# A change to a kernel

A Trainium2 kernel in Tile. Each change is traced through the code before it is run; then its result is given, and at the end why.

## The inputs

From the reference program:

~~~python
D_MODEL = 1024
BATCH = 1
SEQ = 256
DEPTH = 2
MLA_HEADS = 8
QK_NOPE = 64
QK_ROPE = 32
V_HEAD = 64
Q_LORA = 256
KV_LORA = 256
ROPE_THETA = 10000.0
ATTN_BLOCK = 128
SC_GROUPS = 8
SC_WIDTH = 512
SC_K = 3
CF_GROUPS = 8
CF_WIDTH = 512
CF_K = 31
GM_GROUPS = 4
GM_WIDTH = 512
GM_CHUNK = 128
N_BRANCH = 4
FFN_HIDDEN = -(-8 * D_MODEL // (3 * 256)) * 256
N_IN = Q_LORA + KV_LORA + QK_ROPE + 3 * SC_WIDTH + 2 * CF_WIDTH + 2 * GM_WIDTH + N_BRANCH * D_MODEL
EPS = 1e-6
CHUNK = 64
N_MEM = 256
NORM_EPS = 1e-6
NEG_INF = -1e30
RWKV_HEADS = 8
RWKV_HEAD_DIM = 64
RWKV_DIM = RWKV_HEADS * RWKV_HEAD_DIM
RWKV_DECAY_RANK = 64
RWKV_A_RANK = 64
RWKV_V_RANK = 32
RWKV_GATE_RANK = 128
RWKV_LNX_EPS = 1e-5 * RWKV_HEAD_DIM
RWKV_SIZES = (RWKV_DIM, RWKV_DIM, RWKV_DIM, RWKV_DECAY_RANK, RWKV_A_RANK, RWKV_GATE_RANK)
RWKV_COLS = sum(RWKV_SIZES)
DSA_HEADS = 8
DSA_HEAD_DIM = 64
DSA_DIM = DSA_HEADS * DSA_HEAD_DIM
IDX_HEADS = 8
IDX_DIM = 64
DSA_TOPK_MAX = 256
Q_BLOCK = 128
def setup_inputs(seed=0):
    out = dict(first_inputs(seed))
    for name, value in second_inputs(seed + 1).items():
        if name != "x":
            out[name + "_2"] = value
    return out
def setup_inputs(seed=0):
    import zlib
    import numpy as np
    out = dict(_drawn_inputs(seed))
    spreads = {}
    factors = {'mla_q_norm': 7.928,
     'mla_kv_norm': 5.704,
     'cf_conv_b': 2.674,
     'cf_ln_b': 4.345,
     'gm_ln_b': 3.812,
     'gm_bs': 5.0,
     'gate_b': 4.464,
     'norm_mix_2': 5.937,
     'rwkv_w2_2': 25.582,
     'rwkv_a0_2': 8.0,
     'rwkv_v0_2': 3.642,
     'rwkv_kk_2': 64.0,
     'rwkv_ka_2': 8.0,
     'rwkv_lnx_g_2': 64.0,
     'rwkv_lnx_b_2': 64.0,
     'dsa_q_norm_2': 55.007,
     'dsa_k_norm_2': 58.519,
     'idx_k_norm_2': 50.946,
     'norm_mem_2': 34.821,
     'mem_tok_norm_2': 31.7,
     'mem_q_norm_2': 33.262,
     'mem_k_norm_2': 33.202,
     'norm_ffn_2': 37.293,
     'moe_bias_2': 58.528,
     'rwkv_w0_2': 3.644}
    for name, (base, spread) in spreads.items():
        noise = np.random.default_rng([zlib.crc32(name.encode()), seed]).standard_normal(out[name].shape)
        drawn = base * np.exp(spread * noise) if base else spread * noise
        out[name] = jnp.asarray(drawn.astype(out[name].dtype))
    for name, factor in factors.items():
        out[name] = (out[name] * factor).astype(out[name].dtype)
    return out
~~~

## The kernel

This version passes the check below. Parts that the changes do not touch are left out, as marked.

~~~python
import math
from collections import deque
from contextlib import ExitStack
import numpy as np
import concourse.bass as bass
import concourse.tile as tile
from concourse import mybir
F32 = mybir.dt.float32
F32R = mybir.dt.float32r
I32 = mybir.dt.int32
AF = mybir.ActivationFunctionType
OP = mybir.AluOpType
AX = mybir.AxisListType
PSUM = bass.MemoryType.PSUM
# ... lines 15 to 35 left out
OPOST = ('p00 g00 p01 r0 g01 u00 q00 u01 q01 g10 s0 p10 n00 n01 T0 h00 l00 p11 r1 h01 l01 g11 F0 '
         'u10 q10 u11 q11 s1 n10 n11 T1 h10 l10 h11 l11 F1')
OADD = ('u00 q00 u01 q01 s0 u10 n00 n01 T0 h00 l00 h01 l01 F0 '
        'q10 u11 q11 s1 n10 n11 T1 h10 l10 h11 l11 F1')
OADDM = 'u00 q00 u01 q01 s0 u10 q10 n00 u11 n01 q11 s1 T0 h00 l00 h01 n10 l01 n11 T1 h10 l10 h11 l11'
ONEW = 'q00 q01 s0 n00 n01 T0 h00 l00 h01 l01 F0 q10 q11 s1 n10 n11 T1 h10 l10 h11 l11 F1'
TF, TM, TE = 6, 5, 4
RORD = (12, 13, 4, 5, 6, 7, 0, 1, 2, 3, 8, 9, 10, 11)
SC1 = ('ccckcchhchhhhhhvxvxvvacssassaxxssasassaassusuuuurggguggagggg'
# ... lines 45 to 53 stand in the diff
_PFM_SPEC = [('mixpre', 8), ('ffnpre', 8), ('qkvn', 4), ('scw', 12), ('cfw', 124), ('cfb', 4), ('cflg', 4),
             ('cflb', 4), ('gateb', 32),
             ('mix2', 8), ('mem2', 8), ('memtok', 8), ('ffn2', 8), ('mu', 14), ('a0', 4), ('kk', 4), ('ka', 4),
             ('rk', 4), ('v0', 4), ('mqn', 1), ('mkn', 1)]
_o = 0
# ... lines 59 to 63 left out
CST = {}
# ... lines 65 to 72 left out
_CS2_SPEC = [('amask', 512), ('bo', 128), ('l16', 128), ('mu', 16), ('cum', 256), ('hsel', 2)]
# ... lines 74 to 113 left out
def pack(inp):
# ... lines 115 to 123 left out
        row = dict(mixpre=_fm(z['norm_mix_pre'][l]), ffnpre=_fm(z['norm_ffn_pre'][l]),
                   qkvn=np.concatenate([_fm(z['mla_q_norm'][l]), _fm(z['mla_kv_norm'][l])], 1),
                   scw=np.concatenate([_fm(z['sc_conv_w'][l][k]) for k in range(3)], 1),
                   cfw=np.concatenate([_fm(z['cf_conv_w'][l][k]) for k in range(31)], 1),
                   cfb=_fm(z['cf_conv_b'][l]), cflg=_fm(z['cf_ln_g'][l]), cflb=_fm(z['cf_ln_b'][l]),
                   gateb=_fm(z['gate_b'][l].reshape(-1)),
# ... lines 130 to 133 left out
        pf.append(np.concatenate([row[n] for n, _ in _PFM_SPEC], 1))
    d['pfm'] = np.stack(pf)
    d['gnorm'] = np.stack([z[n] for n in GN], 1)
    a1, c1, s1, g1, u1, v1, gt, uq, ukv, ob, ou, fi, fo, fa = [[] for _ in range(14)]
    first = lambda w: _as(w[:, :512].reshape(1024, 2, 2, 128).transpose(0, 2, 1, 3).reshape(1024, 512), 2)
    for l in range(2):
# ... lines 140 to 143 left out
        pair = lambda a, b: _ws(np.stack([a.reshape(1024, 4, 128), b.reshape(1024, 4, 128)], 2).reshape(1024, 1024), 128)
# ... lines 145 to 155 left out
        ob.append(np.stack([_ws(z[m][l], 256) for m in ('w_o_mla', 'w_o_sc', 'w_o_cf', 'w_o_gm')]))
# ... lines 157 to 207 left out
def build(tc, A, out, stages=None, dbg=None):
# ... lines 209 to 211 left out
    with ctx:
        mk = lambda n, b, **k: ctx.enter_context(tc.tile_pool(name=n, bufs=b, **k))
        cp = mk("cp", 1, side="right")
# ... lines 215 to 217 left out
        scr = mk("scr", 3, side="right")
# ... lines 219 to 224 left out
        def psum(name="ps"):
            return ps.tile([128, 512], F32, name=name, tag="ps")
        def pmm(name="pm"):
# ... lines 228 to 230 left out
        def tiny(w=8, name="tiny"):
            return st.tile([128, w], F32, name=name, tag="t%d" % w)
# ... lines 233 to 235 left out
        gn0 = cp.tile([128, 1024], F32, name="gn", tag="gn")
# ... lines 237 to 239 left out
        C = lambda n: cst[:, CST[n][0]:CST[n][0] + CST[n][1]]
# ... lines 241 to 254 left out
        def wload(src, n, pl=None, parts=None):
# ... lines 256 to 283 left out
        def split(h, l, src, scale=None):
# ... lines 285 to 332 left out
            gains.append(cp.tile([128, 1024], F32, name="gn", tag="gn"))
            nc.sync.dma_start(gains[-1], A['gnorm'][l, GN.index(n):GN.index(n) + 1].to_broadcast([128, 1024]))
        def norm_x(first=None, free=0, order=None):
            u = pend.pop() if pend else dict(step={}, order=ONEW, xn=None, close=lambda: None)
            gn = gains.pop()
# ... lines 338 to 361 left out
            step = dict(u['step'], q=square, s=stat, n=scale, T=turn, h=high, l=low,
                        F=(lambda t: first(t, (hh, hl))) if first else lambda t: None)
            E_ = mybir.EngineType
# ... lines 365 to 373 left out
        def head(jobs, ahead):
            pz = [[pmm(nm)[:, :n] for t in range(2)] for nm, n, _ in jobs]
            todo = []
# ... lines 377 to 381 left out
            got = []
# ... lines 383 to 404 left out
        def tables():
            with tc.tile_pool(name="tabs", bufs=1) as tp:
# ... lines 407 to 439 left out
        def post_norm(po, grow, close):
# ... lines 441 to 450 left out
            def update(t, n):
                xc = xt[:, t, HALF[n]]
                dve.scalar_tensor_tensor(xc, pn[:, t, HALF[n]], r[t], xc, op0=OP.mult, op1=OP.add)
# ... lines 454 to 474 left out
        def mix1(l):
# ... lines 476 to 492 left out
            o_ = PFM['cflg'][0]
# ... lines 494 to 540 left out
            def heads():
# ... lines 542 to 584 left out
            ya = br_tiles("ya")
# ... lines 586 to 779 left out
            gens = dict(c=conv_in(), h=heads(), k=rope_keys(), x=scores(), a=attend(), v=gate_v(), s=short_conv(), u=gate_u(), n=conf_norm(),
# ... lines 781 to 794 left out
            flat = lambda v_: v_.rearrange('p a b -> p (a b)')
# ... lines 796 to 799 left out
        def ffn_core(wa, wi, wo, nt, ahead):
# ... lines 801 to 804 left out
            with tc.tile_pool(name="ff", bufs=1) as fp:
# ... lines 806 to 829 left out
        def ffn1(l):
            es, grow = ExitStack(), []
            def opened():
                grow.append(es.enter_context(tc.tile_pool(name="fg", bufs=1)).tile([128, 1024], F32, name="grow2"))
                def ahead():
                    nc.sync.dma_start(grow[0], A['gpost'][l, 1:2].to_broadcast([128, 1024]))
# ... lines 836 to 839 left out
        def as_512(src, h, ngr=4, n=512, pn="pz", gs=None, pz=None, tail=1):
            pz = pz or [pmm(pn) for t in range(2)]
            kt = 8 // ngr
            gs = list(gs or range(ngr))
            for part in [[g] for g in gs[:-tail]] + [gs[-tail:]]:
                ws = [sub3(wload(src[g], kt * n), kt) for g in part]
# ... lines 846 to 848 left out
                for t, g, k4 in order:
                    k, c, w = g * kt + k4, slice(t * 128, (t + 1) * 128), ws[g - part[0]]
                    mm3(pz[t][:, :n], (h[0][:, k, c], h[1][:, k, c]), (w[0][:, k4], w[1][:, k4]), k == 0, k == 7)
            return pz
        def add_x(po, defer=False):
            def update(t, n):
                dve.tensor_tensor(xt[:, t, HALF[n]], xt[:, t, HALF[n]], po[t][n], op=OP.add)
            pend.append(dict(step=dict(u=update), xn=None, close=lambda: None, order=OADD))
            if not defer:
                settle()
        def heads_rstd(src, nh, d):
            q = scr.tile([128, 512], F32, name="hsq", tag="s512")[:, :nh * d]
            act.activation(q, src, AF.Square)
            ss = tiny(8, "hss")[:, :nh]
            dve.tensor_reduce(ss, q.rearrange("p (h d) -> p h d", h=nh), axis=AX.X, op=OP.add)
            return rstd(ss, nh, 1.0 / d, 1e-6)
        vfirst = cp.tile([128, 4, 256], F32, name="vfirst")
        def mix2(l):
            part, rest = head([("pk2", 200, [(A['w2k'][l, g], 4) for g in range(2)]),
                               ("pq2", 512, [(A['w2i'][l, g], 2) for g in range(4)])], 5)
            h = norm_x(part)
            with tc.tile_pool(name="r1", bufs=1) as rp, tc.tile_pool(name="ry", bufs=1, side="right") as yp:
                q4 = lambda nm, tg, sh=(4, 256), dt=F32: rp.tile([128] + list(sh), dt, name=nm, tag="q" + tg)
# ... lines 872 to 880 stand in the diff
                if l:
                    v1t = rp.tile([128, 4, 32], F32, name="v1t", tag="sg")
                    nc.sync.dma_start(v1t, A['rv1'])
                    v2t = a2t[0:32]
                    nc.sync.dma_start(v2t, A['rv2'])
                omu = rp.tile([128, 14], F32, name="omu")
                dve.tensor_scalar(omu, G(l, 'mu'), -1.0, 1.0, op0=OP.mult, op1=OP.add)
                ha = rp.tile([128, 8], F32, name="ha")
                o_ = PFM['a0'][0]
                dve.tensor_scalar(ha[:, 0:4], pfms[l][:, o_:o_ + 4], 0.5, None, op0=OP.mult)
                dve.tensor_scalar(ha[:, 4:8], G(l, 'ka'), 0.5, None, op0=OP.mult)
                oka = rp.tile([128, 4], F32, name="oka")
                dve.tensor_scalar(oka, G(l, 'ka'), -0.5, 1.0, op0=OP.mult, op1=OP.add)
                ybh = yp.tile([128, 4, 256], F32R, name="ybh")
                ybl = yp.tile([128, 4, 256], F32R, name="ybl")
                dp_cm = tc.tile_pool(name="dsa", bufs=1)
                dp = dp_cm.__enter__()
                gr = dp.tile([128, 3, 64], F32, name="gr")
                nc.sync.dma_start(gr, A['dng'][l:l + 1].to_broadcast([128, 3, 64]))
                tab = dp.tile([128, 3, 2, 2, 64], F32, name="tab")
                for gi in range(3):
                    for t in range(2):
                        dve.tensor_tensor(tab[:, gi, t].rearrange("p c (a b) -> p c a b", a=2),
                                          t2[:, t, :, None, :].to_broadcast([128, 2, 2, 32]),
                                          gr[:, gi].rearrange("p (a b) -> p a b", a=2)[:, None].to_broadcast([128, 2, 2, 32]),
# ... lines 906 to 912 left out
                db_cm = tc.tile_pool(name="dsb", bufs=2)
# ... lines 914 to 916 left out
                def rope(o, x, ta, tb, nh):
                    m = db.tile([128, 2, 512], F32, name="rm", tag="p4")
                    a = m[:, 0, :nh * 64].rearrange("p (h d) -> p h d", h=nh)
                    b = m[:, 1, :nh * 64].rearrange("p (h d) -> p h d", h=nh)
                    dve.tensor_tensor(a, x, ta, op=OP.mult)
                    dve.tensor_tensor(b, x, tb, op=OP.mult)
# ... lines 923 to 929 stand in the diff
                    act.activation(gt[:, n], p, AF.Tanh, scale=0.5)
                def branch(b, gt, y, jn, pl=None):
                    w = sub3(wload(A['w2b'][l, b, jn], 1024), 4)
                    p = bank2("pb", pl or pmm)
                    for i in range(2):
# ... lines 935 to 942 stand in the diff
                def keys(pk):
                    kd = db.tile([128, 2, 2, 2, 64], F32, name="kd", tag="ro")
                    for t in range(2):
                        r = heads_rstd(pk[t][:, 0:128], 2, 64)
                        kn = scr.tile([128, 2, 128], F32, name="kn", tag="s256")[:, :, :64]
                        dve.tensor_tensor(kn, pk[t][:, 0:128].rearrange("p (a b) -> p a b", a=2),
                                          r[:, :, None].to_broadcast([128, 2, 64]), op=OP.mult)
                        rope(kd[:, t, :, 0], kn, tab[:, 1:3, t, 0], tab[:, 1:3, t, 1], 2)
                        dve.tensor_copy(kd[:, t, :, 1], kd[:, t, :, 0])
                        act.activation(vd[:, t], pk[t][:, None, 128:192].to_broadcast([128, 2, 64]), AF.Copy)
                        dve.tensor_scalar(iw[:, t], pk[t][:, 192:200], 0.125 * 8 ** -0.5, None, op0=OP.mult)
                    p = psum("pT")
# ... lines 955 to 959 left out
                def queries(t, pq, dT, tables):
                    ro = db.tile([128, 8, 64], F32, name="ro", tag="ro")
                    if tables is None:
                        m_ = db.tile([128, 2, 512], F32, name="rm", tag="p4")
                        for cs in range(2):
                            dve.tensor_tensor(m_[:, cs].rearrange("p (h a d) -> p (h a) d", h=8, a=2),
                                              pq[t].rearrange("p (h d) -> p h d", h=16),
                                              t2[:, t, cs:cs + 1].to_broadcast([128, 16, 32]), op=OP.mult)
                        ma, mb = [m_[:, cs].rearrange("p (h d) -> p h d", h=8) for cs in range(2)]
                        dve.tensor_tensor(ro[:, :, 0:32], ma[:, :, 0:32], mb[:, :, 32:64], op=OP.subtract)
                        dve.tensor_tensor(ro[:, :, 32:64], ma[:, :, 32:64], mb[:, :, 0:32], op=OP.add)
                    else:
                        rope(ro, pq[t].rearrange("p (h d) -> p h d", h=8), tab[:, 0, t, 0:1].to_broadcast([128, 8, 64]),
                             tab[:, 0, t, 1:2].to_broadcast([128, 8, 64]), 8)
                        r = heads_rstd(pq[t], 8, 64)
                        dve.tensor_scalar(rq[:, t], r, 0.125, None, op0=OP.mult)
                    p = psum("pT")
# ... lines 977 to 980 left out
                def par_banks(nm, nk):
                    return [psum(nm).rearrange("p (a b) -> p a b", a=2)[:, :, :nk] for i in range(2)]
                def scores(t, g, bias):
# ... lines 984 to 989 left out
                    pp_ = par_banks("psx", nk)
                    for jj in range(2):
                        for i in range(2):
                            r_ = slice(i * 64, (i + 1) * 64)
# ... lines 994 to 1006 left out
                def attend(t):
                    nk = 128 * (t + 1)
                    sco = db.tile([128, 256], F32, name="sco")[:, :nk]
                    for jj in range(2):
                        pp_ = par_banks("pix", nk)
                        for j in range(2):
                            for i in range(2):
                                r_ = slice(i * 64, (i + 1) * 64)
# ... lines 1015 to 1034 left out
                    for g in range(2):
# ... lines 1036 to 1048 left out
                        for i in range(2):
                            r_ = slice(i * 64, (i + 1) * 64)
                            o_ = (r_, slice(2 * g, 2 * g + 2), slice(t * 128, (t + 1) * 128))
# ... lines 1052 to 1063 left out
                        dve.scalar_tensor_tensor(o[:, 1:256], p[:, 0:255], G(l, 'mu', n), o[:, 1:256],
                                                 op0=OP.mult, op1=OP.add)
# ... lines 1066 to 1068 left out
                AR = rp.tile([128, 4, 2, 2, 128], F32, name="AR")
                En = q4("En", "E")
                dl = rp.tile([128, 4], F32, name="dl")
                Pe = rp.tile([128, 4], F32, name="Pe")
# ... lines 1073 to 1109 left out
                got = {}
# ... lines 1111 to 1113 left out
                def prepare():
# ... lines 1115 to 1138 left out
                    av = q4("av", "F")
# ... lines 1140 to 1165 left out
                    for f in range(4):
# ... lines 1167 to 1171 left out
                        dve.tensor_tensor(av[:, f], av[:, f], En[:, f], op=OP.mult)
                        dve.tensor_tensor(En[:, f], En[:, f], kT[:, f], op=OP.mult)
                    dump('AR', AR)
                    dump('bt', av)
                    dump('kt', En)
                    dump('vT', vT)
                    Vt, BK = q4("Vt", "B", (2, 512)), q4("BK", "G", (2, 512))
                    got.update(Vt=Vt, BK=BK, av=av, bon=bon)
                    for src, dsts in ((vT, (Vt[:, 0], Vt[:, 1])), (av, (BK[:, 0],)), (En, (BK[:, 1],))):
                        for t, o in enumerate(dsts):
                            p = pmm("pT")
                            for f in range(4):
                                pe.transpose(p[:, f * 128:(f + 1) * 128], src[:, f, t * 128:(t + 1) * 128], ident)
                            act.activation(o, p, AF.Copy)
                            yield
                    sg = got['sg'] = rp.tile([128, 256], F32, name="sg", tag="sg")
# ... lines 1188 to 1195 left out
                gens = dict(a=attend(0), b=attend(1), r=project(RORD), c=cumulate(), d=once(decay), k=once(key_norms),
                            p=prepare(), q=once(queries, 0, pq, qT2, tab), s=once(queries, 1, pq, qT2, tab))
                def run(script):
                    for c_ in script:
                        if c_ == 'G':
                            fill(1)
                        elif c_ != ' ':
                            next(gens[c_])
                run(SCR[0])
                db_cm.__exit__(None, None, None)
                dp_cm.__exit__(None, None, None)
                dump('ybh2', ybh.bitcast(F32))
                run(SCR[1])
                with tc.tile_pool(name="r2", bufs=1) as r2:
# ... lines 1210 to 1216 stand in the diff
                    Vt, BK, av, bon, sg = [got[n] for n in ('Vt', 'BK', 'av', 'bon', 'sg')]
                    def products(t):
                        LG = got['LG%d' % t] = q4("LG%d" % t, "AD"[t], (8, 128))
                        pool.memset(LG, 0.0)
# ... lines 1221 to 1246 stand in the diff
                            dve.tensor_tensor(ld, ld, mu[:, None, :].to_broadcast([128, 4, 16]), op=OP.add)
# ... lines 1248 to 1283 stand in the diff
                        for g in range(2):
                            p = psum("pm1")
                            for i in range(4):
                                pe.matmul(p[:, i * 128:(i + 1) * 128], lms[g][:, i], T[:, 4 * g + i], start=True, stop=True)
                            m1 = scr.tile([128, 4, 128], F32, name="m1s", tag="s512")
# ... lines 1289 to 1291 left out
                        for g in range(2):
                            m1 = m1s[g]
                            p1, p2 = psum("pdT"), psum("pdY")
                            for i in range(4):
                                pe.matmul(p1[:, i * 128:(i + 1) * 128], Y[:, 4 * g + i], m1[:, i], start=True, stop=True)
                            for i in range(4):
                                pe.matmul(p2[:, i * 128:(i + 1) * 128], m1[:, i], Y[:, 4 * g + i], start=True, stop=True)
                            dve.tensor_tensor(f2(T[:, hg(g)]), f2(T[:, hg(g)]), p1, op=OP.add)
                            dve.tensor_tensor(f2(Y[:, hg(g)]), f2(Y[:, hg(g)]), p2, op=OP.add)
                        yield
                        for w_ in (32, 64):
                            v4 = lambda t_, r: t_[r, :4 * w_].rearrange("p (a b) -> p a b", a=4)
                            m1s = []
                            for g in range(2):
                                m1 = scr.tile([128, 4, 64], F32, name="m1w", tag="s256")
                                m1s.append(m1)
                                for j in range(64 // w_):
                                    e_, o_ = slice(2 * j * w_, (2 * j + 1) * w_), slice((2 * j + 1) * w_, (2 * j + 2) * w_)
                                    p = psum("pm1")
                                    for i in range(4):
                                        pe.matmul(p[o_, i * w_:(i + 1) * w_], LG[e_, 4 * g + i, o_], T[e_, 4 * g + i, e_],
                                                  start=True, stop=True)
                                    act.activation(m1[o_, :, :w_], v4(p, o_), AF.Copy)
                            yield
                            for g in range(2):
                                m1 = m1s[g]
                                for j in range(64 // w_):
                                    e_, o_ = slice(2 * j * w_, (2 * j + 1) * w_), slice((2 * j + 1) * w_, (2 * j + 2) * w_)
                                    if w_ == 32 and j == 0:
                                        p1 = psum("pdT")
                                        for i in range(4):
                                            pe.matmul(p1[o_, i * w_:(i + 1) * w_], Y[o_, 4 * g + i, o_], m1[o_, i, :w_],
                                                      start=True, stop=True)
                                        act.activation(T[o_, hg(g), e_], v4(p1, o_), AF.Copy)
                                    p2 = psum("pdY")
                                    for i in range(4):
                                        pe.matmul(p2[e_, i * w_:(i + 1) * w_], m1[o_, i, :w_], Y[o_, 4 * g + i, o_],
# ... lines 1329 to 1383 stand in the diff
                        sq = scr.tile([128, 512], F32, name="sqy", tag="s512")
                        act.activation(sq, y, AF.Square)
                        v8 = lambda t_: t_.rearrange("p (h d) -> p h d", h=8)
                        va = tiny(8, "va")
                        dve.tensor_reduce(va, v8(sq), axis=AX.X, op=OP.add)
                        r = rstd(va, 8, 1.0 / 64, 64e-5)
                        dve.tensor_tensor(v8(y), v8(y), r[:, :, None].to_broadcast([128, 8, 64]), op=OP.mult)
                        dve.tensor_tensor(y, y, lnx[:, 0], op=OP.mult)
                        dve.tensor_tensor(y, y, bv[:, t], op=OP.add)
                        pg = psum("pgt")
# ... lines 1394 to 1396 left out
                        p = psum("pT")
                        for i in range(4):
                            pe.transpose(p[:, i * 128:(i + 1) * 128], y[:, i * 128:(i + 1) * 128], ident)
                        if not ya:
                            ya.extend([q4("ya2h", "A", dt=F32R), q4("ya2l", "H", dt=F32R)])
# ... lines 1402 to 1414 stand in the diff
                        pool.tensor_tensor(bv[:, t], bv[:, t], lnx[:, 1], op=OP.add)
                    run(SCR[4])
                    fill(20)
                for c_, g_ in gens.items():
# ... lines 1419 to 1427 stand in the diff
                    split(mh[0][:, 2 * j:2 * j + 2], mh[1][:, 2 * j:2 * j + 2], m[:, 2 * j:2 * j + 2], 0.5)
                po = as_1024(A['w2o'][l], 8, mh, 2)
                ctx2.__exit__(None, None, None)
                add_x(po)
        def mem(l):
            with tc.tile_pool(name="mm", bufs=1) as mp, tc.tile_pool(name="mmb", bufs=2) as mb:
# ... lines 1434 to 1442 left out
                def headsT(pq, gcol, o, scale):
                    for t in range(2):
                        qn = scr.tile([128, 4, 128], F32, name="qn", tag="s512")
                        if scale:
                            r = heads_rstd(pq[t], 4, 128)
                            dve.tensor_tensor(qn, pq[t].rearrange("p (h d) -> p h d", h=4),
                                              r[:, :, None].to_broadcast([128, 4, 128]), op=OP.mult)
                        else:
                            act.activation(qn.rearrange("p h d -> p (h d)"), pq[t], AF.Copy)
                        p = psum("pT")
# ... lines 1453 to 1523 left out
        def moe(h):
            with tc.tile_pool(name="xl", bufs=1) as xl, tc.tile_pool(name="xp", bufs=1) as xp, \
                    tc.tile_pool(name="xb", bufs=1) as xb, tc.tile_pool(name="xw", bufs=9) as xw:
# ... lines 1527 to 1569 left out
                gt, sel = sm("gt"), sm("sel")
# ... lines 1571 to 1601 left out
                def experts(base):
# ... lines 1603 to 1645 left out
                    for e2 in range(4):
                        if e2:
                            he = gather(e2)
                        for ei in range(2):
# ... lines 1650 to 1653 left out
                            for c in range(3):
# ... lines 1655 to 1658 left out
                                for gu in range(2):
                                    p = pmm("pgu")[:, :n]
                                    for kg in range(4):
                                        src = A['xg'][e, c, gu, kg] if c < 2 else A['xg2'][e, gu, kg]
# ... lines 1663 to 1674 left out
                                fs = slice(c * 4, c * 4 + n // 128)
                                split(fT[0][:, fs].rearrange("p a b -> p (a b)"),
                                      fT[1][:, fs].rearrange("p a b -> p (a b)"), p[:, :n])
                            py = [pmm("py") for n in range(2)]
                            for k in range(11):
                                w = wload(A['xd'][e, k], 1024, alt())
                                for n in range(2):
                                    ns = slice(n * 512, (n + 1) * 512)
                                    mm3(py[n], (fT[0][:, k], fT[1][:, k]), (w[0][:, ns], w[1][:, ns]), k == 0, k == 10)
                            yh = (xb.tile([128, 1024], F32R, name="yyh", tag="yyh", bufs=1),
                                  xb.tile([128, 1024], F32R, name="yyl", tag="yyl", bufs=1))
                            for n in range(2):
                                ns = slice(n * 512, (n + 1) * 512)
                                split(yh[0][:, ns], yh[1][:, ns], py[n], gs[:, e:e + 1])
                            for t in range(2):
                                for n in range(2):
                                    ns = slice(n * 512, (n + 1) * 512)
                                    p = psum("pcb")
# ... lines 1693 to 1705 left out
        settle()
        for t in range(2):
            for n in range(2):
                ns = slice(n * 512, (n + 1) * 512)
                nc.sync.dma_start(out[t * 128:(t + 1) * 128, ns], xt[:, t, ns])
# ... lines 1711 to 1717 stand in the diff
        aps[name] = nc.dram_tensor(f"in_{name}_dram", a.shape, mybir.dt.from_np(a.dtype), kind="ExternalInput").ap()
    o = nc.dram_tensor("out_0_dram", (1, 256, 1024), F32, kind="ExternalOutput").ap()
    with tile.TileContext(nc) as tc:
        build(tc, aps, o[0])
    r = _run(nc, [arrays], core_ids=[0])
    return r.results[0]["out_0_dram"]
~~~

## The check

Each version is built for the chip and then run in the instruction-level simulator with its race detector on. The run must end, and the outputs must be finite and agree with the reference within bounds. A version can fail by a data race, a semaphore race, a deadlock, NaN or inf, wrong values, a read of memory that it has not written, or a refusal by the build. The simulator fills memory that was never written with NaN and refuses most reads of bytes that still belong to an earlier tile. Tile gives a tile its slot at its first write; tiles of one tag take their slots in the order in which the code first writes them, while other ready work may be reordered; a deadlock over slots is found when the kernel is built.

## Change 1, to the kernel above

~~~diff
--- before.py
+++ after.py
@@ -45,9 +45,9 @@
        'gggggggcggggggggggggggggggngggngngggggggggg')
 SCR = ['GarrqsbrrrarrrGadaarccarccakrbGrbrbbrGbpb',
        'pppGpppGGpppppp',
-       'uuGuuGwwwwvvvv',
-       'iGxxxxjGG',
-       'eeeeeeGeGyyyfyfffffGfzGzzmGnmGGn']
+       'uuGuuvvGvvwwwwxxxx',
+       'iyG',
+       'eGfefefGefefGeGfefyyGyzyzzzGmzGmnGGGn']
 def _fm(v):
     return v.reshape(-1, 128).T
 PFM = {}
@@ -872,9 +872,9 @@
                 c2 = rp.tile([128, 258], F32, name="c2")
                 nc.sync.dma_start(c2, A['cst2'][:, CS2['cum'][0]:CS2['cum'][0] + 258])
                 cum, hsel = c2[:, :256], c2[:, 256:258]
-                w2t = rp.tile([65, 512], F32, name="w2t")
+                w2t = rp.tile([128, 512], F32, name="w2t", tag="w2t")[0:65]
                 nc.sync.dma_start(w2t, A['rw2'][l])
-                a2t = rp.tile([128, 512], F32, name="a2t")
+                a2t = rp.tile([128, 512], F32, name="a2t", tag="a2t")
                 nc.sync.dma_start(a2t[64:128], A['ra2'][l])
                 g2t = rp.tile([128, 512], F32, name="g2t")
                 nc.sync.dma_start(g2t, A['rg2'][l])
@@ -923,7 +923,12 @@
                     dve.tensor_tensor(o[:, :, 0:32], a[:, :, 0:32], b[:, :, 32:64], op=OP.subtract)
                     dve.tensor_tensor(o[:, :, 32:64], a[:, :, 32:64], b[:, :, 0:32], op=OP.add)
                 m = hp.tile([128, 8, 256], F32, name="merged2", tag="x8")
-                gt0 = rp.tile([128, 8, 256], F32, name="gt0")
+                big = lambda nm: rp.tile([128, 4096], F32, name=nm, tag="big")
+                gts = []
+                def gt0():
+                    if not gts:
+                        gts.append(big("gt0")[:, :2048].rearrange("p (a b) -> p a b", a=8))
+                    return gts[0]
                 def gate(b, gt, n):
                     p = pmm("pg")[:, :256]
                     ws_tile(p, sub3(wload(A['w2g'][l, b * 8 + n], 1024), 8), h, 8)
@@ -935,8 +940,9 @@
                         ws_tile(p[:, i], w, y, 4, i)
                     js = slice(jn * 2, jn * 2 + 2)
                     dve.scalar_tensor_tensor(gt[:, js], gt[:, js], 1.0, p, op0=OP.add, op1=OP.mult)
-                todo = deque([lambda b=b, gt=gt, n=n: gate(b, gt, n) for b, gt in ((1, m), (0, gt0)) for n in range(8)] +
-                             [lambda jn=jn: branch(1, m, (ybh, ybl), jn) for jn in range(4)])
+                todo = deque([lambda n=n: gate(1, m, n) for n in range(8)] +
+                             [lambda jn=jn: branch(1, m, (ybh, ybl), jn) for jn in range(4)] +
+                             [lambda n=n: gate(0, gt0(), n) for n in range(8)])
                 def fill(n):
                     for _ in range(min(n, len(todo))):
                         todo.popleft()()
@@ -1210,7 +1216,8 @@
                     ck = r2.tile([128, 784], F32, name="ck")
                     nc.sync.dma_start(ck, A['cst2'][:, :784])
                     ami, bo, l16, mu = ck[:, :512].bitcast(I32), ck[:, 512:640], ck[:, 640:768], ck[:, 768:784]
-                    S = r2.tile([128, 4, 64], F32, name="S")
+                    S = r2.tile([128, 4, 128], F32, name="S")
+                    pool.memset(S, 0.0)
                     f2 = lambda v_: v_.rearrange("p a b -> p (a b)")
                     bo3 = bo.rearrange("p (b n) -> p b n", b=8)
                     hg = lambda g: slice(4 * g, 4 * g + 4)
@@ -1221,26 +1228,30 @@
                         Abs = got['Ab%d' % t] = []
                         c = slice(t * 128, (t + 1) * 128)
                         for g in range(2):
-                            r_ = slice(g * 64, (g + 1) * 64)
                             Ab = r2.tile([128, 4, 384], F32, name="Ab%d%d" % (t, g))
                             pool.memset(Ab, 0.0)
                             Abs.append(Ab)
-                            for i in range(4):
-                                p = psum("pA")
-                                rhs = AR[r_, i, t].rearrange("p a b -> p (a b)")
-                                pe.matmul(p[:, 0:256], av[r_, i, c], rhs, start=True, stop=True)
-                                pe.matmul(p[:, 256:512], En[r_, i, c], rhs, start=True, stop=True)
-                                dve.copy_predicated(LG[:, 4 * g + i], ami[:, 0:128], p[:, 0:128])
-                                dve.copy_predicated(Ab[:, i], ami[:, 128:512], p[:, 128:512])
-                                if i % 2:
-                                    yield
+                        for i in range(4):
+                            pp_ = [psum("pA") for g in range(2)]
+                            for o_, src in ((0, av), (256, En)):
+                                for g in range(2):
+                                    r_ = slice(g * 64, (g + 1) * 64)
+                                    pe.matmul(pp_[g][:, o_:o_ + 256], src[r_, i, c], AR[r_, i, t].rearrange("p a b -> p (a b)"),
+                                              start=True, stop=True)
+                            for g in range(2):
+                                dve.copy_predicated(LG[:, 4 * g + i], ami[:, 0:128], pp_[g][:, 0:128])
+                                dve.copy_predicated(Abs[g][:, i], ami[:, 128:512], pp_[g][:, 128:512])
+                            yield
+                    B2 = []
                     def blocks(t):
                         LG = got['LG%d' % t]
                         LD = r2.tile([128, 8, 16], F32, name="LD", bufs=2)
-                        Bb = got['Bb%d' % t] = r2.tile([128, 8, 16, 16], F32, name="Bb", tag="Bb")
+                        if not t:
+                            B2.append(big("B2"))
+                        Bb = B2[0][:, t * 2048:(t + 1) * 2048].rearrange("p (a b c) -> p a b c", a=8, b=16)
                         for g in range(2):
                             W = scr.tile([128, 4, 8, 16], F32, name="W", tag="s512")
-                            dve.tensor_tensor(W.rearrange("p h b n -> p h (b n)"), LG[:, hg(g)],
+                            pool.tensor_tensor(W.rearrange("p h b n -> p h (b n)"), LG[:, hg(g)],
                                               bo[:, None, :].to_broadcast([128, 4, 128]), op=OP.mult)
                             ld = LD[:, hg(g)]
                             dve.tensor_reduce(ld, W.rearrange("p h b n -> p h n b"), axis=AX.X, op=OP.add)
@@ -1248,36 +1259,37 @@
                             for i in range(2):
                                 h2 = slice(4 * g + 2 * i, 4 * g + 2 * i + 2)
                                 E_ = scr.tile([128, 2, 16, 16], F32, name="E_", tag="s512")
-                                dve.tensor_tensor(E_, LD[:, h2, None, :].to_broadcast([128, 2, 16, 16]),
+                                (pool if i else dve).tensor_tensor(E_, LD[:, h2, None, :].to_broadcast([128, 2, 16, 16]),
                                                   mu[:, None, :, None].to_broadcast([128, 2, 16, 16]), op=OP.mult)
                                 p = psum("pE")
                                 pe.matmul(p, bo, E_.rearrange("p a b c -> p (a b c)"), start=True, stop=True)
                                 act.activation(Bb[:, h2].rearrange("p a b c -> p (a b c)"), p, AF.Copy)
                                 yield
-                    def inverse16(t):
-                        Bb = got['Bb%d' % t]
-                        V = got['V%d' % t] = r2.tile([128, 8, 16], F32, name="V", bufs=2)
-                        dve.tensor_copy(V, mu[:, None, :].to_broadcast([128, 8, 16]))
-                        BT = Bb.rearrange("p h u n -> p h n u")
+                    V = r2.tile([128, 16, 16], F32, name="V")
+                    def inverse16():
+                        dve.tensor_copy(V, mu[:, None, :].to_broadcast([128, 16, 16]))
+                        BT = B2[0].rearrange("p (h u n) -> p h n u", h=16, u=16)
                         for n in range(1, 16):
-                            q = r2.tile([128, 8, 16], F32, name="q", bufs=2)
+                            q = r2.tile([128, 16, 16], F32, name="q", bufs=2)
                             dve.tensor_tensor(q[:, :, :n + 1], V[:, :, :n + 1], BT[:, :, n, :n + 1], op=OP.mult)
                             dve.tensor_reduce(V[:, :, n], q[:, :, :n + 1], axis=AX.X, op=OP.add)
                         yield
                     def doubling(t):
-                        LG, V = got['LG%d' % t], got['V%d' % t]
-                        Y, T = q4("Y%d" % t, "HE"[t], (8, 128)), q4("T%d" % t, "C", (8, 128))
+                        LG = got['LG%d' % t]
+                        Y = q4("Y%d" % t, "HE"[t], (8, 128))
+                        T = cp.tile([128, 8, 128], F32, name="T1", tag="gn") if t else q4("T0", "C", (8, 128))
                         got['Y%d' % t] = Y
                         lms, m1s = [], []
                         for g in range(2):
                             dve.tensor_tensor(Y[:, hg(g)].rearrange("p h (b n) -> p h b n", b=8),
-                                              V[:, hg(g), None, :].to_broadcast([128, 4, 8, 16]),
+                                              V[:, 8 * t + 4 * g:8 * t + 4 * g + 4, None, :].to_broadcast([128, 4, 8, 16]),
                                               bo3[:, None].to_broadcast([128, 4, 8, 16]), op=OP.mult)
                             p = psum("pT")
                             for i in range(4):
                                 pe.transpose(p[:, i * 128:(i + 1) * 128], Y[:, 4 * g + i], ident)
                             act.activation(f2(T[:, hg(g)]), p, AF.Copy)
-                            lm = scr.tile([128, 4, 128], F32, name="lm", tag="s512")
+                            o_ = t * 2048 + g * 512
+                            lm = B2[0][:, o_:o_ + 512].rearrange("p (a b) -> p a b", a=4)
                             pool.tensor_tensor(lm, LG[:, hg(g)], l16[:, None, :].to_broadcast([128, 4, 128]), op=OP.mult)
                             lms.append(lm)
                         yield
@@ -1329,55 +1341,63 @@
                                                   start=True, stop=True)
                                     dve.tensor_copy(Y[e_, hg(g), o_], v4(p2, e_))
                             yield
-                    hcs = [[(f, slice((2 * f + g) * 64, (2 * f + g + 1) * 64),
-                             slice(g * 256 + f * 64, g * 256 + (f + 1) * 64)) for f in range(4)] for g in range(2)]
                     yy = []
                     def chunk(t):
-                        Y, Ab = got['Y%d' % t], got['Ab%d' % t]
-                        R = scr.tile([128, 512], F32, name="R", tag="s512")
-                        U = scr.tile([128, 512], F32, name="U", tag="s512")
-                        for g in range(2):
-                            r_, gc = slice(g * 64, (g + 1) * 64), slice(g * 256, (g + 1) * 256)
-                            p = psum("pR")
-                            for f, hc, ic in hcs[g]:
-                                pe.matmul(p[:, ic], Ab[g][:, f, 128:256], Vt[:, t, hc], start=True, stop=not t)
-                                if t:
-                                    pe.matmul(p[:, ic], AR[r_, f, t, 0], S[r_, f], start=False, stop=True)
-                            (act.copy if g else dve.tensor_copy)(R[:, gc], p[:, gc])
-                        yield
+                        Ab = got['Ab%d' % t]
+                        R = rp.tile([128, 512], F32, name="R", tag="w2t")
+                        U = rp.tile([128, 512], F32, name="U", tag="a2t")
+                        heads = [(f, g, slice((2 * f + g) * 64, (2 * f + g + 1) * 64)) for f in range(4) for g in range(2)]
+                        two = [slice(f * 128, (f + 1) * 128) for f in range(4)]
+                        def own(p, o_):
+                            for k, (f, g, hc) in enumerate(heads):
+                                pe.matmul(p[:, hc], Ab[g][:, f, o_:o_ + 128], Vt[:, t, hc], start=k == 0, stop=False,
+                                          skip_group_check=True)
+                        def state(p, e):
+                            for f in range(4):
+                                pe.matmul(p[:, two[f]], AR[:, f, t, e], S[:, f], start=False, stop=f == 3, skip_group_check=True)
+                        def halves(o, p):
+                            dve.tensor_copy(o[:, 0:256], p[:, 0:256])
+                            act.copy(o[:, 256:512], p[:, 256:512])
+                        p = psum("pR")
+                        own(p, 128)
+                        if t:
+                            yield
+                            state(p, 0)
+                        halves(R, p)
+                        yield
+                        if t:
+                            pY = psum("pY")
+                            own(pY, 256)
+                            state(pY, 1)
+                            yield
                         p = psum("pU")
-                        for g in range(2):
-                            gc = slice(g * 256, (g + 1) * 256)
-                            for f, hc, ic in hcs[g]:
-                                pe.matmul(p[:, ic], Y[:, 4 * g + f], R[:, ic], start=True, stop=True)
-                            (act.copy if g else dve.tensor_copy)(U[:, gc], p[:, gc])
-                        yield
+                        for f, g, hc in heads:
+                            pe.matmul(p[:, hc], got['Y%d' % t][:, 4 * g + f], R[:, hc], start=True, stop=True)
+                        halves(U, p)
                         if t == 0:
                             p = psum("pSn")
+                            for f in range(4):
+                                pe.matmul(p[:, two[f]], BK[:, 1, two[f]], Vt[:, 0, two[f]], start=f == 0, stop=False, skip_group_check=True)
+                            yield
+                            pY = psum("pY")
+                            own(pY, 256)
+                            yield
+                            for f in range(4):
+                                pe.matmul(p[:, two[f]], BK[:, 0, two[f]], U[:, two[f]], start=False, stop=f == 3, skip_group_check=True)
                             for g in range(2):
-                                r_, gc = slice(g * 64, (g + 1) * 64), slice(g * 256, (g + 1) * 256)
-                                for f, hc, ic in hcs[g]:
-                                    pe.matmul(p[r_, ic], BK[:, 1, hc], Vt[:, 0, hc], start=True, stop=False)
-                                    pe.matmul(p[r_, ic], BK[:, 0, hc], U[:, ic], start=False, stop=True)
-                                dve.tensor_tensor(S[r_], p[r_, gc].rearrange("p (f v) -> p f v", f=4),
+                                r_ = slice(g * 64, (g + 1) * 64)
+                                dve.tensor_tensor(S[r_, :, r_], p[r_].rearrange("p (f c) -> p f c", f=4)[:, :, r_],
                                                   Pe[r_, :, None].to_broadcast([64, 4, 64]), op=OP.mult)
                             yy.append(q4("yy", "G", (2, 512)))
-                            yield
-                        y = yy[0][:, t]
-                        y4 = y.rearrange("p (f e v) -> p f e v", f=4, e=2)
-                        for g in range(2):
-                            r_, gc = slice(g * 64, (g + 1) * 64), slice(g * 256, (g + 1) * 256)
-                            p = psum("pY")
-                            for f, hc, ic in hcs[g]:
-                                pe.matmul(p[:, ic], Ab[g][:, f, 256:384], Vt[:, t, hc], start=True, stop=False)
-                                if t:
-                                    pe.matmul(p[:, ic], AR[r_, f, t, 1], S[r_, f], start=False, stop=False)
-                                pe.matmul(p[:, ic], Ab[g][:, f, 0:128], U[:, ic], start=False, stop=True)
-                            p3 = p[:, gc].rearrange("p (f v) -> p f v", f=4)
-                            mean = tiny(4, "mean")
-                            dve.tensor_reduce(mean, p3, axis=AX.X, op=OP.add)
-                            dve.tensor_scalar(mean, mean, 1.0 / 64, None, op0=OP.mult)
-                            dve.tensor_tensor(y4[:, :, g], p3, mean[:, :, None].to_broadcast([128, 4, 64]), op=OP.subtract)
+                        yield
+                        for k, (f, g, hc) in enumerate(heads):
+                            pe.matmul(pY[:, hc], Ab[g][:, f, 0:128], U[:, hc], start=False, stop=k == 7, skip_group_check=True)
+                        p3 = pY.rearrange("p (h v) -> p h v", h=8)
+                        mean = tiny(8, "mean")
+                        dve.tensor_reduce(mean, p3, axis=AX.X, op=OP.add)
+                        dve.tensor_scalar(mean, mean, 1.0 / 64, None, op0=OP.mult)
+                        dve.tensor_tensor(yy[0][:, t].rearrange("p (h v) -> p h v", h=8), p3,
+                                          mean[:, :, None].to_broadcast([128, 8, 64]), op=OP.subtract)
                         yield
                     def finish(t):
                         y, c = yy[0][:, t], slice(t * 128, (t + 1) * 128)
@@ -1402,13 +1422,13 @@
                         split(ya[0][:, :, c], ya[1][:, :, c], p.rearrange("p (a b) -> p a b", a=4))
                         yield
                     ya = []
-                    gens.update(u=products(0), v=products(1), w=blocks(0), x=blocks(1), i=inverse16(0), j=inverse16(1),
+                    gens.update(u=products(0), v=products(1), w=blocks(0), x=blocks(1), i=inverse16(),
                                 e=doubling(0), f=doubling(1), y=chunk(0), z=chunk(1), m=finish(0), n=finish(1))
                     run(SCR[2])
                     lnx = q4("lnx", "F", (2, 512))
                     nc.sync.dma_start(lnx, A['lnx'][l:l + 1].to_broadcast([128, 2, 512]))
                     run(SCR[3])
-                    bv = r2.tile([128, 2, 512], F32, name="bv", tag="Bb")
+                    bv = r2.tile([128, 2, 512], F32, name="bv")
                     for t in range(2):
                         pool.tensor_tensor(bv[:, t].rearrange("p (h d) -> p h d", h=8), Vt[:, t].rearrange("p (h d) -> p h d", h=8),
                                            bon[:, t, :, None].to_broadcast([128, 8, 64]), op=OP.mult)
@@ -1419,9 +1439,9 @@
                     assert next(g_, 0) == 0, c_
                 dump('yah2', ya[0].bitcast(F32))
                 for jn in range(4):
-                    branch(0, gt0, ya, jn, psum if jn > 1 else pmm)
+                    branch(0, gt0(), ya, jn, psum if jn > 1 else pmm)
                     js = slice(jn * 2, jn * 2 + 2)
-                    pool.tensor_tensor(m[:, js], m[:, js], gt0[:, js], op=OP.add)
+                    pool.tensor_tensor(m[:, js], m[:, js], gt0()[:, js], op=OP.add)
                 gload(l, 'norm_mem_2')
                 mh = (hp.tile([128, 8, 256], F32R, name="m2h", tag="hh"), hp.tile([128, 8, 256], F32R, name="m2l", tag="hl"))
                 for j in range(4):
@@ -1711,7 +1731,7 @@
 def kernel(**inputs):
     import concourse.bacc as _bacc
     from concourse.bass_utils import run_bass_kernel_spmd as _run
-    nc = _bacc.Bacc("TRN2", target_bir_lowering=False, num_devices=1, dynamic_dma_scratch_size=2048)
+    nc = _bacc.Bacc("TRN2", target_bir_lowering=False, num_devices=1, dynamic_dma_scratch_size=1024)
     arrays, aps = {}, {}
     for name, a in pack(inputs).items():
         arrays[f"in_{name}_dram"] = a
~~~

### Trace

1. Hunks in order.
- SCR[2..4]: new interleavings; 'j' is gone.
- w2t becomes a [128,512] tile of tag "w2t"; a2t gets tag "a2t".
- gt0 becomes lazy, the first 2048 columns of a [128,4096] tile of tag "big" (rp, bufs=1).
- todo order: 8 gate(1), 4 branch(1), 8 gate(0).
- S is [128,4,128], zeroed on pool.
- products: two "ps" tiles per i.
- blocks: Bb is a half of B2 (tag "big"); W and odd E_ move to pool.
- inverse16: one pass over 16 heads.
- doubling: T1 takes cp tag "gn"; lm lives in B2.
- chunk: R, U on tags "w2t", "a2t"; groups share a bank under one start.
- bv leaves tag "Bb"; gt0() at the end; DMA scratch 2048 to 1024.

2. Do the scripts match the yields? products yields 4 times: u 2+2, v 2+2. blocks yields 2×2: w 4, x 4. i once. doubling: after lm, in the left-out lines 1289 to 1291, after the dT/dY step, and 2×2 in the w_ loop, 7 in all (the old script has 7 e and 7 f). The new SCR[4] 'eGfefefGefefGeGfef' holds e: 1,1,1,2,1,1 = 7 and f: 1,2,2,1,1 = 7. chunk(0) yields after R, after the first pSn group, after own(pY), after S, and at the end: 5; y appears 1 + 2 + 1 + 1 = 5 times. chunk(1) yields after own, after R, after pY, and at the end: 4; 'Gyzyzzz' has 4 z, and 'GmzG' adds a fifth. Recount of chunk(1): `if t: yield` (1), `halves(R, p); yield` (2), `state(pY, 1); yield` (3), the bare `yield` after the `if t == 0` block (4), the final yield (5). Five z match five yields. m and n twice each, as before: old 'mGnmGGn' has m 2, n 2; new 'mzGmnGGGn' has m 2, n 2. The closing assert holds.

3. Does gt0 take "big" before B2 is finished? G count: SCR[0] 'G arrqsbrrrarrr G adaarccarccakrb G rbrbbr G bpb' gives 4; SCR[1] 'ppp G ppp GG pppppp' gives 3, total 7; SCR[2] 2, total 9; SCR[3] 1, total 10. SCR[4]: the Gs after e1, after f3, after f5 and after e6 are numbers 11 to 14. Items 1 to 12 are gate(1) and branch(1), so number 13 is the first gate(0). B2 is first written at w1, earlier, so B2 owns the slot first. B2's last readers are the pm1 matmuls on lms, in e2 and f2; G13 comes after f5. The gt0 write waits on B2's release, which depends on nothing later in the code. No cycle. branch(1) at G9 needs ybh, written by attend in SCR[0].

4. B2 contents. w writes columns 0:2048 (h2 slices 0:2, 2:4, 4:6, 6:8), x writes 2048:4096, both before i. BT with h=16,u=16 gives n=16; head 8t+k sits at (8t+k)·256, matching Bb. V[:, 8t+4g : +4] selects the same heads. lm overwrites B2 at 0, 512, 2048, 2560 after the inverse's reads, in the same tile, a tracked WAR; the four ranges are disjoint.

5. Tags "w2t", "a2t" with one slot. The old tenants are read in the decay and prepare stages, run in SCR[0] and SCR[1]. Order: y1 writes R0; y2 reads R0, writes U0; y4 reads U0 (pSn); z1; y5 reads U0 last; z2 writes R1 (R0 done at y2); z4 writes U1 (after y5). Each new tile follows the last read of the earlier one. At l=1, v2t = a2t[0:32] is consumed in the left-out project/prepare lines, which the scripts finish earlier.

6. T1 on "gn". The previous gain is consumed by norm_x(part) at the head of mix2; `gload(l, 'norm_mem_2')` comes after all of doubling(1). Other gload sites are left out; the printed order has no gain live across doubling.

7. Interleaved doubling and q tags. Y0 is "H", Y1 is "E" (En, last read in products(1)), T0 "C". LG0 "A" and LG1 "D" are read until e6/f6; ya ("A","H") is written in finish(0), after Y0's last read at y2. yy ("G") follows BK's last read at y4. lnx ("F") follows av's reads in products. m1s on "s512" (scr bufs=3): e2 writes two, f1 none now that lm left the tag, e3 reads them, f2 writes two. With Gs between, branch or gate (G11 precedes e2; G12 follows f3). "s256": e4 writes two, f4 writes two more before e5 reads the first pair: order 'efef' is e4 f4 e5 f5. That needs four live m1w tiles against `scr = mk("scr", 3)`.

8. Check of that order with positions. SCR[4]: e1 G f1 e2 f2 e3 f3 G e4 f4 e5 f5 G e6 G f6 e7 f7. This corrects step 7: f2 comes before e3. e2 writes m1s for g=0,1 (tag "s512", slots 1 and 2), provided the yield in lines 1289 to 1291 separates that loop from the dT/dY loop, which the count of 7 requires. f2 writes g=0 into slot 3, and g=1 needs a fourth slot, free only when e3's matmuls have read e2's m1. Is that a cycle? e3's matmuls need Y0, e2's m1 and two "ps" banks; none of them needs f2's second copy as data. Tile may reorder ready work, but tiles of one tag are first written in code order. f2's g=1 pm1 tile is written by its matmuls before e3's pdT, and it holds one bank while its evacuation waits for an "s512" slot. e3's pdT and pdY come next in tag "ps" and need two other banks. par_banks and p1/p2 show at least two slots, and the new chunk code keeps more live. With three or more slots e3 proceeds: pdT, pdY written, both read m1[g=0], the slot releases, and f2's copy runs. The w_=32 case: f4's g=1 tile has j=0,1, two pm1 tiles held while waiting; e5 g=0 needs pdT, pdY, pdY, each evacuated singly into T or Y, so one spare bank suffices: three slots. ps's bufs is left out. In chunk, pSn and pY0 are live through y4, then pY0 and pR1 at z1. The resolution also requires the scheduler to place e3/e5's ACT and PE work ahead of the blocked copy, which it does for ready work.

9. PSUM bits. The Trainium skill, "PSUM — Partial Sum Buffer", states that a start clears the whole bank's bits and later matmuls overwrite where clear, add where set. own(): k=0 starts, k=1..7 overwrite disjoint columns; state() adds over 128 columns with block-diagonal S, off blocks zero from the memset. pSn: f=0 starts, all 128 partitions, second group adds; the diagonal blocks [r_, :, r_] are read. At t=0 pR never gets stop=True and is read; that page says the last flag has no effect and a synchronised partial read is allowed. Products put each row tile in its own bank. halves reads one bank from two engines, serialised as in the old pU.

10. Values. Head columns are now (2f+g)·64 for R, U, pY and yy alike, matching Vt. Pool operands W, E_, lm are all SBUF.

11. Space. "big" 16 KiB replaces gt0 8 KiB; "Bb" 8 KiB goes, bv 4 KiB comes; q +1 KiB, S +1 KiB; about +6 KiB, with 1 KiB won from the scratch. The total cannot be formed.

12. Weighing. No fault is certain from the printed lines. The riskiest place is the fourth live m1/m1w tile against three scr slots, closed by e3/e5 not depending on the blocked copy; a slot deadlock at build is the main alternative, then space. The forecast is a pass.

Verdict before the run: it passes the check (chance of passing: 62 in 100).

### Result

The version passed the check. It also gave the right result on a Trainium2 chip.

## Why change 1 passed

A near version failed with a data race:

~~~text
PsumBankConflict: PSUM bank conflict (core 0): PE WRITE(pR_13377) and the earlier PE WRITE(pR_13377) both use PSUM bank 2, partitions 0-31, and nothing orders them: the earlier instruction is PE instruction #8193 and engine PE is only synchronized with PE instructions through #8176. PSUM collision: two Tensor Engine matmuls from different row tiles (stationary operands at SBUF partitions 0 and 64, tiling mode 64x128) write the same PSUM bank quadrant (partitions 0-127 and 0-127) without ordering. The PE array runs different row tiles of one tiling mode concurrently; on trn2 this is NRT error 1004 (PSUM_COLLISION) at 4 or more fp32 columns per matmul and silently wrong sums at 1-2 columns.
[cut]
~~~

From that version to this one (the hunks that bear on the fault; 2 others are left out):

~~~diff
--- before.py
+++ after.py
@@ -1217,5 +1217,6 @@
                     nc.sync.dma_start(ck, A['cst2'][:, :784])
                     ami, bo, l16, mu = ck[:, :512].bitcast(I32), ck[:, 512:640], ck[:, 640:768], ck[:, 768:784]
-                    S = r2.tile([128, 4, 64], F32, name="S")
+                    S = r2.tile([128, 4, 128], F32, name="S")
+                    pool.memset(S, 0.0)
                     f2 = lambda v_: v_.rearrange("p a b -> p (a b)")
                     bo3 = bo.rearrange("p (b n) -> p b n", b=8)
@@ -1348,15 +1347,13 @@
                         R = rp.tile([128, 512], F32, name="R", tag="w2t")
                         U = rp.tile([128, 512], F32, name="U", tag="a2t")
-                        flat = [(g,) + v_ for g in range(2) for v_ in hcs[g]]
-                        pair = [(g,) + hcs[g][f] for f in range(4) for g in range(2)]
-                        rows = lambda g: slice(g * 64, (g + 1) * 64)
+                        heads = [(f, g, slice((2 * f + g) * 64, (2 * f + g + 1) * 64)) for f in range(4) for g in range(2)]
+                        two = [slice(f * 128, (f + 1) * 128) for f in range(4)]
                         def own(p, o_):
-                            for k, (g, f, hc, ic) in enumerate(flat):
-                                pe.matmul(p[:, ic], Ab[g][:, f, o_:o_ + 128], Vt[:, t, hc], start=k == 0, stop=False,
+                            for k, (f, g, hc) in enumerate(heads):
+                                pe.matmul(p[:, hc], Ab[g][:, f, o_:o_ + 128], Vt[:, t, hc], start=k == 0, stop=False,
                                           skip_group_check=True)
                         def state(p, e):
-                            for k, (g, f, hc, ic) in enumerate(pair):
-                                pe.matmul(p[:, ic], AR[rows(g), f, t, e], S[rows(g), f], start=False, stop=k == 7,
-                                          skip_group_check=True)
+                            for f in range(4):
+                                pe.matmul(p[:, two[f]], AR[:, f, t, e], S[:, f], start=False, stop=f == 3, skip_group_check=True)
                         def halves(o, p):
                             dve.tensor_copy(o[:, 0:256], p[:, 0:256])
@@ -1375,30 +1372,31 @@
                             yield
                         p = psum("pU")
-                        for g, f, hc, ic in flat:
-                            pe.matmul(p[:, ic], got['Y%d' % t][:, 4 * g + f], R[:, ic], start=True, stop=True)
+                        for f, g, hc in heads:
+                            pe.matmul(p[:, hc], got['Y%d' % t][:, 4 * g + f], R[:, hc], start=True, stop=True)
                         halves(U, p)
                         if t == 0:
                             p = psum("pSn")
-                            for k, (g, f, hc, ic) in enumerate(pair):
-                                pe.matmul(p[rows(g), ic], BK[:, 1, hc], Vt[:, 0, hc], start=k < 2, stop=False, skip_group_check=True)
+                            for f in range(4):
+                                pe.matmul(p[:, two[f]], BK[:, 1, two[f]], Vt[:, 0, two[f]], start=f == 0, stop=False, skip_group_check=True)
                             yield
                             pY = psum("pY")
                             own(pY, 256)
                             yield
-                            for g, f, hc, ic in pair:
-                                pe.matmul(p[rows(g), ic], BK[:, 0, hc], U[:, ic], start=False, stop=f == 3, skip_group_check=True)
+                            for f in range(4):
+                                pe.matmul(p[:, two[f]], BK[:, 0, two[f]], U[:, two[f]], start=False, stop=f == 3, skip_group_check=True)
                             for g in range(2):
-                                dve.tensor_tensor(S[rows(g)], p[rows(g), g * 256:(g + 1) * 256].rearrange("p (f v) -> p f v", f=4),
-                                                  Pe[rows(g), :, None].to_broadcast([64, 4, 64]), op=OP.mult)
+                                r_ = slice(g * 64, (g + 1) * 64)
+                                dve.tensor_tensor(S[r_, :, r_], p[r_].rearrange("p (f c) -> p f c", f=4)[:, :, r_],
+                                                  Pe[r_, :, None].to_broadcast([64, 4, 64]), op=OP.mult)
                             yy.append(q4("yy", "G", (2, 512)))
                         yield
-                        for k, (g, f, hc, ic) in enumerate(flat):
-                            pe.matmul(pY[:, ic], Ab[g][:, f, 0:128], U[:, ic], start=False, stop=k == 7, skip_group_check=True)
-                        p3 = pY.rearrange("p (g f v) -> p g f v", g=2, f=4)
-                        mean = tiny(8, "mean").rearrange("p (g f) -> p g f", g=2)
+                        for k, (f, g, hc) in enumerate(heads):
+                            pe.matmul(pY[:, hc], Ab[g][:, f, 0:128], U[:, hc], start=False, stop=k == 7, skip_group_check=True)
+                        p3 = pY.rearrange("p (h v) -> p h v", h=8)
+                        mean = tiny(8, "mean")
                         dve.tensor_reduce(mean, p3, axis=AX.X, op=OP.add)
                         dve.tensor_scalar(mean, mean, 1.0 / 64, None, op0=OP.mult)
-                        dve.tensor_tensor(yy[0][:, t].rearrange("p (f e v) -> p e f v", f=4, e=2), p3,
-                                          mean[:, :, :, None].to_broadcast([128, 2, 4, 64]), op=OP.subtract)
+                        dve.tensor_tensor(yy[0][:, t].rearrange("p (h v) -> p h v", h=8), p3,
+                                          mean[:, :, None].to_broadcast([128, 8, 64]), op=OP.subtract)
                         yield
                     def finish(t):
~~~

The most fragile place is `state` in `chunk`, where all eight heads now share one `pR` tile, and so one bank. The rule is in the message and in the Trainium skill, "PSUM — Partial Sum Buffer": matmuls from different row tiles of one tiling mode may not write one bank × quadrant at once, and queue order does not separate them.

The near version issued `pe.matmul(p[:, ic], AR[rows(g), f, t, e], S[rows(g), f], ...)` with g alternating 0, 1. Its stationary operands have 64 rows and start at partitions 0 and 64, and both write partitions 0-127 of `pR`. That matches the message's "tiling mode 64x128" and `pR_13377`. The original kernel used the same 64-row slices, but took a new `psum("pR")` for each g.

This version issues `pe.matmul(p[:, two[f]], AR[:, f, t, e], S[:, f], ...)`: four matmuls over all 128 rows, so no two row tiles meet. The heads stay apart because S is [128, 4, 128], only `S[r_, :, r_]` receives state, and `pool.memset(S, 0.0)` zeroes the other blocks. Without the memset those blocks would be read unwritten (not run). The near `state(p, e)` likely held the same conflict wherever else it was called (not run).

The trace in hindsight. Step 9 carried the pass: the block-diagonal S and one start per bank. It tested row tiles only in products, never in `state`, where the near version failed; step 12 ranked the scr slots as riskiest instead.

Step 2's "and at the end: 4" for chunk(1) is false; there are 5 yields, as its recount found. Step 7's order on "s512", with e3 reading before f2 writes, is also false; SCR[4] runs f2 before e3, as step 8 corrected.

Step 8 rested on the left-out slot count of ps and on the scheduler moving e3 and e5 ahead; steps 5 and 6 rested on left-out readers of w2t, a2t and gn; step 11 formed no total. The pass settles the slot deadlock, space and the unstopped pR group.

To carry over. When a change merges per-head PSUM tiles into one tile, check the start partition and row count of each matmul's stationary operand: slices at partitions 0 and 64, in one tiling mode, that write the same bank quadrants without ordering collide. A full 128-row matmul avoids that, provided the off-diagonal blocks of its other operand are written as zero first.
